# A change to a kernel

A Trainium2 kernel in Tile. Each change is traced through the code before it is run; then its result is given, and at the end why.

## The inputs

From the reference program:

~~~python
D_MODEL = 1024
BATCH = 1
SEQ = 512
DEPTH = 1
CHUNK = 64
HEAD_DIM = 64
N_HEADS_SB = 4
N_HEADS_CH = 8
CONV_CH = 256
CONV_WIDTH = 3
N_PREV_CHUNKS = 8
BAND = (N_PREV_CHUNKS + 1) * CHUNK
REL_CLIP = 128
Q_BLOCK = 128
D_SB = N_HEADS_SB * HEAD_DIM
D_CH = N_HEADS_CH * HEAD_DIM
D_MIX = D_SB + D_CH + CONV_CH
D_IN = 3 * D_SB + 3 * D_CH + 3 * CONV_CH
N_OUT_GROUPS = D_MIX // HEAD_DIM
D_FF = ((8 * D_MODEL // 3 + 255) // 256) * 256
EPS = 1e-6
CONV_CH_2 = D_MODEL
CONV_WIDTH_2 = 31
N_Q_HEADS = 16
N_KV_HEADS = 2
GROUP = N_Q_HEADS // N_KV_HEADS
ATTN_W = N_Q_HEADS * HEAD_DIM
KV_W = N_KV_HEADS * HEAD_DIM
WINDOW = 128
BLOCK = 128
ROPE_THETA = 10000.0
PEER_HEADS = 8
N_KEYS = 128
N_EXPERTS = N_KEYS * N_KEYS
PEER_DKEY = 256
PEER_DHALF = PEER_DKEY // 2
PEER_TOPK = 16
PEER_CHUNK = 128
IN_COLS = 2 * CONV_CH_2 + ATTN_W + 2 * KV_W + 2 * D_MODEL
NEG = -1e30
_drawn_inputs = setup_inputs
def setup_inputs(seed=0):
    out = dict(first_inputs(seed))
    for name, value in second_inputs(seed + 1).items():
        if name != "x":
            out[name + "_2"] = value
    return out
def setup_inputs(seed=0):
    import zlib
    import numpy as np
    out = dict(_drawn_inputs(seed))
    spreads = {}
    factors = {'q_norm_w': 4.404,
     'k_norm_w': 5.506,
     'out_norm_w': 3.567,
     'ffn_norm_w': 4.873,
     'norm1_g_2': 8.0,
     'b_in_2': 8.0,
     'conv_b_2': 64.0,
     'conv_ln_g_2': 64.0,
     'conv_ln_b_2': 64.0,
     'attn_sinks_2': 200.0,
     'norm2_g_2': 64.0,
     'final_g_2': 23.037}
    for name, (base, spread) in spreads.items():
        noise = np.random.default_rng([zlib.crc32(name.encode()), seed]).standard_normal(out[name].shape)
        drawn = base * np.exp(spread * noise) if base else spread * noise
        out[name] = __import__('jax').numpy.asarray(drawn.astype(out[name].dtype))
    for name, factor in factors.items():
        out[name] = (out[name] * factor).astype(out[name].dtype)
    return out
~~~

## The kernel

This version passes the check below. Parts that the changes do not touch are left out, as marked.

~~~python
import math
from itertools import chain
from contextlib import ExitStack
import numpy as np
import concourse.bass as bass
import concourse.tile as tile
from concourse import mybir
F32 = mybir.dt.float32
F32R = mybir.dt.float32r
BF16 = mybir.dt.bfloat16
I32 = mybir.dt.int32
U32 = mybir.dt.uint32
AF = mybir.ActivationFunctionType
ALU = mybir.AluOpType
AX = mybir.AxisListType
PSUM = bass.MemoryType.PSUM
DRAM = bass.MemoryType.DRAM
P = 128
T = 512
D = 1024
KT = 8
NB = 4
EPS = 1e-6
NEG = -1e30
NFF = 22
NOCT = 16
TBB = 5
TUNE = dict(l1=5, sb=2, l2=5, z1=3.5, zk=0.0, w1=3.0, s1=6.0, sk=0.003, p1=3.0, stag=1.0, s2=4.0, p2=2.8, r1=2.5, r2=5.0,
            o2=3.0, cv=1.0, cg=1.7, g=3.0, gy=6.0)
SEQ1 = "v012a3gggggg"
GSP = (2, 4, 6, 8)
CVG = (1, 3, 5)
PRE1 = ((0, 3, 4, 1, 2), (6, 5), (7,))
TC = 16
NTC = T // TC
NRES = 2
VORD = list(range(NOCT - 1, NOCT - 1 - NRES, -1)) + list(range(NOCT - NRES))
PAR = {}
_n = 0
for _name, _w in (("attn_norm", 8), ("out_norm", 8), ("ffn_norm", 8), ("qn", 1), ("kn", 1), ("cw1", 6),
                  ("norm1", 8), ("b_in", 42), ("cw2", 248), ("cb2", 8), ("ln_g", 8), ("ln_b", 8),
                  ("norm2", 8), ("final", 8), ("inv", 1), ("sinks", 16), ("bv", 128), ("rbc", 8)):
    PAR[_name] = (_n, _w)
    _n += _w
NPAR = _n
U_GLU = 24 + 8 + 66
NU_BASE = U_GLU + 42 + 24 + 16
class Merge:
    def __init__(self, **width):
        self.t = 0.0
        self.width = width
        self.active = []
        self.queue = {k: [] for k in width}
    def spawn(self, lane, gen):
        self.queue[lane].append(gen)
        self.fill(lane)
    def fill(self, lane):
        while self.queue[lane] and sum(e[2] == lane for e in self.active) < self.width[lane]:
            self.active.append([self.t, self.queue[lane].pop(0), lane])
    def side(self, lanes=None):
        s = min((e for e in self.active if lanes is None or e[2] in lanes), key=lambda e: e[0])
        self.t = max(self.t, s[0])
        try:
            cost, gap = next(s[1])
        except StopIteration:
            self.active.remove(s)
            self.fill(s[2])
            return
        self.t += cost
        s[0] = self.t + gap
    def drain(self, lanes):
        while any(e[2] in lanes for e in self.active):
            self.side()
    def run(self, gen):
        out = []
        def top():
            out.append((yield from gen))
        for cost in top():
            if isinstance(cost, tuple):
                self.drain(cost)
                continue
            if callable(cost):
                while not cost():
                    self.side()
                continue
            self.t += cost
            while self.active and min(e[0] for e in self.active) <= self.t:
                self.side()
        return out[0]
def body(tc, a, upto=None, auto=False):
    nc = tc.nc
    V, S, G, PE = nc.vector, nc.scalar, nc.gpsimd, nc.tensor
    with ExitStack() as ctx:
        if not auto:
            ctx.enter_context(tc.manual_schedule())
        def mkpool(stack, name, **k):
            return stack.enter_context(tc.tile_pool(name=name, bufs=1, **k))
        cst = mkpool(ctx, "cst")
        wp = mkpool(ctx, "wp")
        hx = mkpool(ctx, "hx")
        ap = mkpool(ctx, "ap")
        def slot(name, dt=F32):
            return ap.tile([P, KT, T], dt, tag="slot", name=name, bufs=2)
        dr = mkpool(ctx, "dr", space=DRAM)
        preload = lambda i: nc.scalar.preload_act_table_set(i)
        xT = cst.tile([P, KT, T], F32, name="xT")
        x_in = a["x_t"].rearrange("p (k t) -> p k t", k=KT)
        par = cst.tile([P, NPAR], F32, name="par")
        nc.scalar.dma_start(par, a["par"])
        nc.sync.dma_start(xT[:, 0:2], x_in[:, 0:2])
        def pc(name, i=0, n=1):
            c = PAR[name][0] + i
            return par[:, c:c + n]
        ones = cst.tile([P, P], F32, name="ones")
        V.memset(ones, 1.0)
        nones = cst.tile([P, P], F32, name="nones")
        V.memset(nones, -1.0)
        half = cst.tile([P, 64], F32, name="half")
        V.memset(half, -0.5)
        ident = cst.tile([P, P], F32, name="ident")
        G.affine_select(ident, ones, pattern=[[1, P]], base=0, channel_multiplier=-1,
                        compare_op=ALU.is_equal, fill=0.0)
        ntri = cst.tile([P, P], F32, name="ntri")
        G.affine_select(ntri, nones, pattern=[[-1, P]], base=0, channel_multiplier=1,
                        compare_op=ALU.is_ge, fill=0.0)
        AHEAD = 2
        NU = NU_BASE + 256
# ... lines 128 to 130 left out
        def src(i):
            if i < NU_BASE:
                return a["w"], i // 2
            i -= NU_BASE
            return (a["u"], i // 2) if i < 128 else (a["v"], (i - 128) // 2)
        def feed(upto_unit):
            upto_unit = min(upto_unit, NU)
            while st["split"] < upto_unit:
                i = st["split"]
                while st["dma"] < min(i + 3, NU):
                    j = st["dma"]
                    t, n = src(j)
                    raws[j // 2] = wp.tile([P, 2, D], F32, tag="raw", name=f"raw{j}", bufs=2)
                    pr_ = t[n].rearrange("p (u c) -> p u c", u=2)
                    if j == 0:
                        for e in range(2):
                            nc.sync.dma_start(raws[0][:, e], pr_[:, e])
                            nc.sync.dma_start(xT[:, 2 + 3 * e:5 + 3 * e], x_in[:, 2 + 3 * e:5 + 3 * e])
                    else:
                        nc.sync.dma_start(raws[j // 2], pr_)
                    st["dma"] += 2
                r = raws[i // 2][:, i % 2, :]
                hi = wp.tile([P, D], F32R, tag="whi", name=f"w{i}h", bufs=3)
                lo = wp.tile([P, D], F32R, tag="wlo", name=f"w{i}l", bufs=3)
# ... lines 155 to 158 left out
        def unit(ahead=AHEAD):
            i = st["use"]
            feed(i + 1 + ahead)
            st["use"] += 1
            return parts.pop(i)
        prod_n = [0]
        cur = [None]
        def prod():
            if prod_n[0] % 8 == 0:
                cur[0] = unit()
            c = (prod_n[0] % 8) * P
            prod_n[0] += 1
            return cur[0][0][:, c:c + P], cur[0][1][:, c:c + P]
        def mm3(out, lh, ll, rh, rl, first, last):
            PE.matmul(out, lh, rl, start=first, stop=False)
            PE.matmul(out, ll, rh, start=False, stop=False)
            PE.matmul(out, lh, rh, start=False, stop=last)
        pps = ExitStack()
        ctx.enter_context(pps)
        psm = mkpool(pps, "psm", space=PSUM)
        ph = ExitStack()
        ctx.enter_context(ph)
        wk = mkpool(ph, "wk")
        NT2 = 48
        def t2(name, dt=F32):
            return wk.tile([P, T], dt, tag="t2", name=name, bufs=NT2)
        def pmm(name):
            return psm.tile([P, T], F32, tag="ps", name=name, bufs=8)
        psd = pmm
        def linear(hs, name):
            o = pmm(name)
            n = len(hs)
            for k in range(n):
                lh, ll = prod()
                mm3(o, lh, ll, hs[k][0], hs[k][1], k == 0, k == n - 1)
                yield 0.65
            return o
        def split(src, name, scale=None, lo_eng=V):
            h, l = t2(name + "h", F32R), t2(name + "l", F32R)
            if scale is None:
                S.activation(h, src, AF.Copy)
                lo_eng.tensor_tensor(l, src, h.bitcast(F32), ALU.subtract)
            else:
                S.activation(h, src, AF.Copy, scale=scale)
                lo_eng.scalar_tensor_tensor(l, src, scale, h.bitcast(F32), ALU.mult, ALU.subtract)
            return h, l
        def sumsq(acc, xk, k, name, E=V):
            if k == 0:
                acc = hx.tile([P, T], F32, tag="acc", name=name + "acc")
                S.activation(acc, xk, AF.Square)
            else:
                sq = t2(f"{name}sq{k}")
                S.activation(sq, xk, AF.Square)
                E.tensor_tensor(acc, acc, sq, ALU.add)
            return acc
        def rms_steps(acc, name, out, gap=0.0):
            yield 0, gap
            s_ = psd(name + "st")
            for b in range(NB):
                PE.matmul(s_[:, b:b + 1], acc[:, b * P:(b + 1) * P], ones[:, 0:1], start=True, stop=True)
            v = hx.tile([P, 2, NB], F32, tag="r4", name=name + "v", bufs=2)
            V.tensor_scalar(v[:, 0], s_[:, :NB], 1.0 / D, EPS, ALU.mult, ALU.add)
            G.tensor_tensor(v[:, 1], v[:, 0], half[:, :NB], ALU.pow)
            yield 0.3, 1.6
            rb = psd(name + "rb")
            for b in range(NB):
                PE.transpose(rb[:, b * P:(b + 1) * P], v[:, 1, b:b + 1].to_broadcast([P, P]), ident)
            r = hx.tile([P, T], F32, tag="rt", name=name + "r", bufs=1)
            S.activation(r, rb, AF.Copy)
            out[:] = [v[:, 1], r]
            yield 0.9, 0.6
        def norm_in(k, wname, nxt):
            if k == 0:
                cur_n[:] = [slot(wname + "h", F32R), slot(wname + "l", F32R)]
            h, l = cur_n[0][:, k], cur_n[1][:, k]
            S.activation(h, xT[:, k, :], AF.Copy, scale=pc(wname, k))
            V.scalar_tensor_tensor(l, xT[:, k, :], pc(wname, k), h.bitcast(F32), ALU.mult, ALU.subtract)
            nxt.append((h, l))
        cur_n = []
        preload("natural_log_exp_and_others")
        tn = TUNE
        mg = Merge(at=tn["l1"], sb=tn["sb"], ln=1, cv=1, cg=1, ls=1, oh=1)
        run = mg.run
        y_tok = [t2(f"y{k}").rearrange("p (b d) -> p b d", b=NB) for k in range(KT)]
        ys = [None] * KT
        def group_norm(g):
            yg = y_tok[g // 2][:, :, (g % 2) * 64:(g % 2) * 64 + 64]
            sq = wk.tile([P, NB, 64], F32, tag="gsq", name=f"gsq{g}", bufs=1)
            S.activation(sq, yg, AF.Square)
            s_ = wk.tile([P, 3, NB], F32, tag="gst", name=f"gst{g}", bufs=4)
            V.tensor_reduce(s_[:, 0], sq, axis=AX.X, op=ALU.add)
            V.tensor_scalar(s_[:, 1], s_[:, 0], 1.0 / 64, EPS, ALU.mult, ALU.add)
            G.tensor_tensor(s_[:, 2], s_[:, 1], half[:, :NB], ALU.pow)
            V.tensor_tensor(yg, yg, s_[:, 2][:, :, None].to_broadcast([P, NB, 64]), ALU.mult)
        def y_transpose(k):
            pt = psd(f"yT{k}")
            for b in range(NB):
                PE.transpose(pt[:, b * P:(b + 1) * P], y_tok[k][:, b, :], ident)
            ys[k] = split(pt, f"ys{k}", scale=pc("out_norm", k))
        Q = {}
        def sb_head(h):
            q, k = Q[f"qa{h // 2}"], Q[f"ka{h // 2}"]
            rows = slice((h % 2) * 64, (h % 2) * 64 + 64)
            wts = {}
            carry = None
            for kb in (3, 2, 1, 0):
                c0 = kb * P
                n = T - c0
                z = psd(f"z{h}{kb}")
                zz = z[:, c0:]
                PE.matmul(zz, k[rows, c0:c0 + P], q[rows, c0:], start=True, stop=True)
                ab = t2(f"ab{h}{kb}")
                S.activation(ab[:, c0:], zz, AF.Abs)
                S.activation(ab[:, c0:], ab[:, c0:], AF.Exp, scale=-1.0)
                S.activation(ab[:, c0:], ab[:, c0:], AF.Ln, bias=1.0)
                sp = t2(f"sp{h}{kb}")
                V.scalar_tensor_tensor(sp[:, c0:], zz, 0.0, ab[:, c0:], ALU.max, ALU.add)
                G.affine_select(sp[:, c0:c0 + P], sp[:, c0:c0 + P], pattern=[[1, P]], base=0,
                                channel_multiplier=-1, compare_op=ALU.is_gt, fill=0.0)
                yield n * 0.00167, tn["z1"] + n * tn["zk"]
                PE.matmul(zz, ntri, sp[:, c0:], start=False, stop=True, skip_group_check=True)
                if carry is not None:
                    PE.matmul(z[:, c0 + P:], nones, carry[:, c0 + P:], start=False, stop=True,
                              skip_group_check=True)
                w = t2(f"w{h}{kb}")
                S.activation(w[:, c0:], zz, AF.Exp)
# ... lines 285 to 287 left out
                if kb:
                    if carry is not None:
                        V.tensor_tensor(sp[:, c0 + P:], sp[:, c0 + P:], carry[:, c0 + P:], ALU.add)
                    carry = sp
                yield n * 0.003, tn["w1"]
            yield 0, 1.0
            o = psd(f"osb{h}")
# ... lines 295 to 306 left out
        def load_tb(h):
            if h < 8:
                tbs[h] = wk.tile([P, 256], F32, tag="tb", name=f"tb{h}", bufs=TBB)
                nc.sync.dma_start(tbs[h], a["tb"][h])
                G.memset(tbs[h][0:64, 192:256], NEG)
        def ch_head(h):
            q, k = qb_t[h // 2], kb_t[h // 2]
            rows = slice((h % 2) * 64, (h % 2) * 64 + 64)
            yield 0, tn["stag"] * (h % 2)
            tb = tbs.pop(h)
            sm = wk.tile([P, 2, NB], F32, tag="sm", name=f"sm{h}", bufs=5)
            for qb in range(NB):
# ... lines 319 to 328 left out
                m = wk.tile([P, 1], F32, tag="m", name=f"m{h}{qb}", bufs=8)
                V.tensor_reduce(m, s[:, :nk], axis=AX.X, op=ALU.max, negate=True)
                S.activation(s[:, :nk], s[:, :nk], AF.Exp, bias=m, accum_out=sm[:, 0, qb:qb + 1])
                yield nk * 0.00167, tn["s1"] + nk * tn["sk"]
                pt = psd(f"pt{h}{qb}")
                for kb in range(qb + 1):
                    PE.transpose(pt[:, kb * P:(kb + 1) * P], s[:, kb * P:(kb + 1) * P], ident)
                pT = t2(f"pT{h}{qb}")
                if qb % 2:
                    S.activation(pT[:, :nk], pt[:, :nk], AF.Copy)
                else:
                    V.tensor_copy(pT[:, :nk], pt[:, :nk])
                yield nk * 0.00167, tn["p1"]
                o = psd(f"och{h}{qb}")
                for kb in range(qb + 1):
# ... lines 344 to 351 left out
            if h % 2:
                yield 0, tn["gy"]
                y_transpose(2 + h // 2)
                yield 0.9, 0
        def conv_side(c, ac):
            yield 0, 6.0
            pt = psd(f"cvt{c}")
            for b in range(NB):
                PE.transpose(pt[:, b * P:(b + 1) * P], ac[:, b * P:(b + 1) * P], ident)
            V.tensor_copy(y_tok[6 + c], pt.rearrange("p (b d) -> p b d", b=NB))
            group_norm(12 + 2 * c)
            group_norm(13 + 2 * c)
            yield 0.9, tn["gy"]
            y_transpose(6 + c)
            yield 0.9, 0
# ... lines 367 to 371 left out
        rr = []
        mg.spawn("ln", rms_steps(acc, "n1", rr, 4.0))
        va = [t2(f"va{i}").rearrange("p (b c) -> p b c", b=2) for i in range(2)]
        qb_t, kb_t, vb = [], [], []
        qkr = wk.tile([P, 2, 8, NB], F32, name="qkr")
        qkw = cst.tile([P, 1], F32, name="qkw")
        V.tensor_tensor(qkw, pc("qn"), pc("kn"), ALU.mult)
        bsel = wk.tile([P, 2], F32, name="bsel")
# ... lines 380 to 395 left out
        def qk_stat(s, i, sq):
# ... lines 397 to 400 left out
            tmp = wk.tile([P, NB, 2], F32, tag="qkv", name=f"qkv{s}{i}", bufs=2)
# ... lines 402 to 416 left out
        def qk_pair(i, sqs):
            yield from qk_stat(0, i, sqs[0])
            yield from qk_stat(1, i, sqs[1])
            for h in (2 * i, 2 * i + 1):
                mg.spawn("at", ch_head(h))
        def block1():
# ... lines 423 to 425 left out
            for x in SEQ1:
                if x == "a":
                    for i, n in enumerate(("qa0", "qa1", "ka0", "ka1")):
                        o = yield from linear(hs, n)
                        if first:
                            yield ("ln",)
                            first = False
                        Q[n] = t2(n)
                        V.scalar_tensor_tensor(Q[n], o, 0.125 if i < 2 else 1.0, rr[1], ALU.mult, ALU.mult)
                    for b, o in enumerate((yield from v_proj(256, "va", hs))):
                        S.activation(va[b // 2][:, b % 2, :], o[:, :256], AF.Copy, scale=rr[0][:, b:b + 1])
                    for h in range(4):
                        mg.spawn("sb", sb_head(h))
                elif x == "v":
                    for b, o in enumerate((yield from v_proj(512, "vb", hs))):
                        if first:
                            yield ("ln",)
                            first = False
                        t = t2(f"vb{b}")
                        S.activation(t, o, AF.Copy, scale=rr[0][:, b:b + 1])
                        vb.append(t)
                elif x in "0123":
# ... lines 448 to 452 left out
                    for s in range(2):
                        o = yield from linear(hs, f"qkb{s}{i}")
                        if first:
                            yield ("ln",)
                            first = False
                        t = t2(f"qk{s}{i}")
# ... lines 459 to 464 left out
                        sqs.append(sq)
                    mg.spawn("ln", qk_pair(i, sqs))
                else:
                    i = len(gs)
                    o = yield from linear(hs, f"g{i}")
# ... lines 470 to 484 left out
                    V.tensor_tensor(ac, ac, gs[c], ALU.mult)
                    mg.spawn("cv", conv_side(c, ac))
            gs.clear()
            npre = 3
            us = [unit(0) for _ in range(npre)]
            pre = [pmm(f"wo{m}") for m in range(npre)]
            for ks in PRE1:
                for k in ks:
                    if ks is PRE1[-1]:
                        yield ("at", "sb", "ln", "cv")
                    yield lambda k=k: ys[k] is not None
                for m in range(npre):
                    for k in ks:
                        c = slice(k * P, (k + 1) * P)
                        mm3(pre[m], us[m][0][:, c], us[m][1][:, c], ys[k][0], ys[k][1], k == PRE1[0][0], k == PRE1[-1][-1])
                        yield 0.65
            us = hs = None
            feed(st["use"] + 2)
            acc = yield from residual(ys, "wo", "ffn_norm", fs, pre)
            ys[:] = [None] * KT
            return acc
        def residual(hs, name, wname, nxt, pre=()):
            acc = None
            for m in range(KT):
                o = pre[m] if m < len(pre) else (yield from linear(hs, f"{name}{m}"))
                V.tensor_tensor(xT[:, m, :], xT[:, m, :], o, ALU.add)
                norm_in(m, wname, nxt)
                acc = sumsq(acc, xT[:, m, :], m, name)
            return acc
        def dump(ts):
            for k in range(KT):
                nc.sync.dma_start(a["dbg"].rearrange("p (k t) -> p k t", k=KT)[:, k], ts[k])
        fs = []
        acc = run(block1())
        if upto == "x1":
            return dump([xT[:, k] for k in range(KT)])
        mg.spawn("ln", rms_steps(acc, "n2", rr, 2.0))
        hid, ns = [], []
        def ffn():
            for i in range(NFF):
                og = yield from linear(fs, f"gate{i}")
                if i == 0:
                    yield ("ln",)
                ou = yield from linear(fs, f"up{i}")
                g_, u_ = t2(f"sg{i}"), t2(f"su{i}")
# ... lines 530 to 533 left out
                hid.append(split(g_, f"hid{i}", lo_eng=G))
            fs.clear()
            return (yield from residual(hid, "down", "norm1", ns))
        cos_t = wk.tile([P, T], F32, name="cos_t")
        sin_t = wk.tile([P, T], F32, name="sin_t")
        hpi = wk.tile([P, 1], F32, name="hpi")
        V.memset(hpi, math.pi / 2)
        def rope_tables():
            pi_ = wk.tile([P, T], I32, tag="t2", name="posi", bufs=NT2)
# ... lines 543 to 548 left out
            c1 = 6.28125
            c2 = float(np.float32(np.floor((2 * math.pi - c1) * 2.0 ** 21) / 2.0 ** 21))
            c3 = float(np.float32(2 * math.pi - c1 - c2))
            for c in (c1, c2, c3):
                V.scalar_tensor_tensor(ang, kf, -c, ang, ALU.mult, ALU.add)
# ... lines 554 to 557 left out
            yield 0, 0
        preload("silu_and_others")
        mg.spawn("at", rope_tables())
        acc = run(ffn())
        hid.clear()
        if upto == "x2":
            return dump([xT[:, k] for k in range(KT)])
        perm = wk.tile([P, P], F32, name="perm")
        V.memset(perm, 0.0)
        for g in range(2):
            c = 64 * g
            V.tensor_scalar(perm[:, c:c + 32], ident[:, c + 32:c + 64], -1.0, None, ALU.mult)
            V.tensor_copy(perm[:, c + 32:c + 64], ident[:, c:c + 32])
        identb = wk.tile([P, P], BF16, name="identb")
        V.tensor_copy(identb, ident)
        band = wk.tile([P, 2, 4 * P], BF16, name="band")
        zb = wk.tile([P, P], BF16, name="zb")
        V.memset(zb, 0.0)
        for c in range(8):
            blk = band[:, c // 4, (c % 4) * P:(c % 4 + 1) * P]
            if c == 0:
                V.memset(blk, NEG)
            elif c % 2 == 0:
                G.affine_select(blk, zb, pattern=[[1, P]], base=0, channel_multiplier=-1,
                                compare_op=ALU.is_gt, fill=NEG)
            else:
                G.affine_select(blk, zb, pattern=[[-1, P]], base=0, channel_multiplier=1,
                                compare_op=ALU.is_ge, fill=NEG)
        nsk = wk.tile([P, 16], F32, name="nsk")
        V.tensor_scalar(nsk, pc("sinks", 0, 16), -1.0, None, ALU.mult)
        onesd = wk.tile([P, P], F32, name="onesd")
        V.memset(onesd, 1.0 / D)
        mg.spawn("ln", rms_steps(acc, "n3", rr, 2.0))
        cys, s1 = [None] * KT, {}
        def conv31(i, u):
            E, e = (G, "g") if i in CVG else (V, "v")
            acc = t2(f"cy{i}")
            w = lambda j: pc("cw2", i * 31 + j)
            E.tensor_scalar(acc, u, w(30), pc("cb2", i), ALU.mult, ALU.add)
            for s in range(1, 31):
                if E is V:
                    V.scalar_tensor_tensor(acc[:, s:], u[:, :T - s], w(30 - s), acc[:, s:], ALU.mult, ALU.add)
                    yield 0, tn["cv"]
                else:
                    t = t2(f"cvt{i}{s}")
                    S.activation(t[:, s:], u[:, :T - s], AF.Copy, scale=w(30 - s))
                    G.tensor_tensor(acc[:, s:], acc[:, s:], t[:, s:], ALU.add)
                    yield 0, tn["cg"]
            cys[i] = acc
            if e in s1:
                E.tensor_tensor(s1[e], s1[e], acc, ALU.add)
            else:
                s1[e] = t2("s1" + e)
                E.tensor_copy(s1[e], acc)
            yield 0, 0.6
        cs = []
        def layer_norm():
            V.tensor_tensor(s1["v"], s1["v"], s1["g"], ALU.add)
            yield 0, 8.0
            mup = psd("mu")
            PE.matmul(mup, onesd, s1["v"], start=True, stop=True)
            mu = s1["g"]
            S.activation(mu, mup, AF.Copy)
            yield 0.9, 0.5
            acc = None
            for i in range(KT):
                (V, G)[i % 2].tensor_tensor(cys[i], cys[i], mu, ALU.subtract)
                acc = sumsq(acc, cys[i], i, "ln")
                yield 0, 0.8
            lr = []
            yield from rms_steps(acc, "ln", lr, 6.0)
            for i in range(KT):
                V.scalar_tensor_tensor(cys[i], cys[i], pc("ln_g", i), lr[1], ALU.mult, ALU.mult)
                S.activation(cys[i], cys[i], AF.Silu, bias=pc("ln_b", i))
                cs.append(split(cys[i], f"cs{i}", lo_eng=(V, G)[i % 2]))
                yield 0, 1.2
            s1.clear()
            cys.clear()
        kt2, v2, q2 = [], [], [None] * KT
        def rope(t, name, put):
            yield 0, tn["r1"]
            rot = psd(name + "rot")
            PE.matmul(rot, perm, t, start=True, stop=True)
            t_ = t2(name + "r")
            G.tensor_tensor(t_, t, cos_t, ALU.mult)
            V.tensor_tensor(t, rot, sin_t, ALU.mult)
            G.tensor_tensor(t_, t_, t, ALU.add)
            put(t_)
            yield 0.9, tn["r2"]
        os_ = [None] * KT
        def swa(i):
            q, k = q2[i], kt2[0]
            oq = t2(f"oq{i}")
            for n, (pr, e) in enumerate(((0, 0), (0, 1), (1, 0), (1, 1))):
                rows = slice(e * 64, e * 64 + 64)
                head = 2 * i + e
                sc = psd(f"w{i}{n}")
                sv = sc.rearrange("p (b k) -> p b k", b=2)
                PE.matmul(sc, identb, band[:, pr], start=True, stop=False, skip_group_check=True)
                for b in range(2):
                    qb = 2 * pr + b
                    k0 = max(qb - 1, 0) * P
                    PE.matmul(sv[:, b, (P if qb == 0 else 0):], q[rows, qb * P:(qb + 1) * P],
                              k[rows, k0:(qb + 1) * P], start=False, stop=True, skip_group_check=True)
                m = wk.tile([P, 6, 2], F32, tag="m2", name=f"m2{i}{n}", bufs=8)
                sink = nsk[:, head:head + 1].to_broadcast([P, 2])
                V.tensor_reduce(m[:, 0], sv, axis=AX.X, op=ALU.max, negate=True)
                V.scalar_tensor_tensor(m[:, 1], m[:, 0], 0.125, sink, ALU.mult, ALU.min)
                V.tensor_tensor(m[:, 2], m[:, 1], sink, ALU.subtract)
                S.activation(m[:, 3], m[:, 2], AF.Exp)
                s = t2(f"p{i}{n}")
                for b in range(2):
                    S.activation(s[:, b * 256:b * 256 + 256], sv[:, b], AF.Exp, scale=0.125, bias=m[:, 1, b:b + 1],
                                 accum_out=m[:, 4, b:b + 1])
                V.tensor_tensor(m[:, 5], m[:, 3], m[:, 4], ALU.add)
                V.reciprocal(m[:, 5], m[:, 5])
                yield 1.1, tn["s2"]
                pt = psd(f"pt2{i}{n}")
                c0 = P if pr == 0 else 0
                for c in range(c0 // P, 4):
                    PE.transpose(pt[:, c * P:(c + 1) * P], s[:, c * P:(c + 1) * P], ident)
                pT = t2(f"pT2{i}{n}")
                if e:
                    S.activation(pT[:, c0:], pt[:, c0:], AF.Copy)
                else:
                    V.tensor_copy(pT[:, c0:], pt[:, c0:])
                yield 0.86, tn["p2"]
                o = psd(f"o2{i}{n}")
                for b in range(2):
                    qb = 2 * pr + b
# ... lines 688 to 690 left out
                                  v2[qb - 1 + c][:, e * 64:(e + 1) * 64], start=c == cs_[0], stop=c == 1)
                V.tensor_tensor(oq.rearrange("p (b e d) -> p b e d", b=NB, e=2)[:, 2 * pr:2 * pr + 2, e],
                                o[:, :P].rearrange("p (b d) -> p b d", b=2),
                                m[:, 5][:, :, None].to_broadcast([P, 2, 64]), ALU.mult)
                yield 0.86, 0.3
            yield 0, tn["o2"]
            pt = psd(f"oT{i}")
            for b in range(NB):
                PE.transpose(pt[:, b * P:(b + 1) * P], oq[:, b * P:(b + 1) * P], ident)
            os_[i] = split(pt, f"os{i}")
            q2[i] = None
            yield 0.9, 0
        def block2():
            mg.width["at"] = tn["l2"]
            o = yield from linear(ns, "k2")
            yield ("ln",)
            kr = t2("kr")
            V.tensor_tensor(kr, o, rr[1], ALU.mult)
            S.activation(kr, kr, AF.Identity, bias=pc("b_in", 24))
            mg.spawn("at", rope(kr, "k2", kt2.append))
            vt = t2("v2")
            for b, o in enumerate((yield from v_proj(128, "v2", ns))):
                V.scalar_tensor_tensor(vt[:, b * P:(b + 1) * P], o[:, :P], rr[0][:, b:b + 1], pc("bv", 0, P),
                                       ALU.mult, ALU.add)
                v2.append(vt[:, b * P:(b + 1) * P])
            gates_ = []
            def some(upto_):
                while len(gates_) < upto_:
                    i = len(gates_)
                    n, base = (("ga", 34), ("gc", 26))[i // 8]
                    o = yield from linear(ns, f"{n}{i % 8}")
                    t = t2(f"{n}{i % 8}")
                    V.tensor_tensor(t, o, rr[1], ALU.mult)
                    gates_.append((t, base + i % 8))
            for i2 in range(0, KT, 2):
                for i in (i2, i2 + 1):
                    o = yield from linear(ns, f"q2{i}")
                    t = t2(f"qr{i}")
                    V.tensor_tensor(t, o, rr[1], ALU.mult)
                    S.activation(t, t, AF.Identity, bias=pc("b_in", 16 + i))
                    def put(r, i=i):
                        q2[i] = r
                    mg.spawn("at", chain(rope(t, f"q2{i}", put), swa(i)))
                us = []
                for i in (i2, i2 + 1):
                    ov = yield from linear(ns, f"val{i}")
                    u = t2(f"u{i}")
                    V.tensor_tensor(u, ov, rr[1], ALU.mult)
                    og = yield from linear(ns, f"gl{i}")
                    sg = t2(f"sgl{i}")
                    V.tensor_tensor(sg, og, rr[1], ALU.mult)
                    us.append((u, sg))
                for i in (i2, i2 + 1):
                    u, sg = us[i - i2]
                    S.activation(sg, sg, AF.Sigmoid, bias=pc("b_in", 8 + i))
                    V.scalar_tensor_tensor(u, u, pc("b_in", i), sg, ALU.add, ALU.mult)
                    mg.spawn("cg" if i in CVG else "cv", conv31(i, u))
                yield from some(GSP[i2 // 2])
            yield from some(16)
            ns.clear()
            yield ("cv", "cg", "at")
            for t, c in gates_[:KT]:
                S.activation(t, t, AF.Sigmoid, bias=pc("b_in", c))
            ga, gc = [g[0] for g in gates_[:KT]], [g[0] for g in gates_[KT:]]
            mg.spawn("ln", layer_norm())
            for i in range(KT):
                o = yield from linear(os_, f"ao{i}")
                V.tensor_tensor(ga[i], ga[i], o, ALU.mult)
            os_.clear()
            yield ("ln",)
            for t, c in gates_[KT:]:
                S.activation(t, t, AF.Sigmoid, bias=pc("b_in", c))
            gates_.clear()
            ms = []
            for i in range(KT):
                oc = yield from linear(cs, f"co{i}")
                t = gc[i]
                V.tensor_tensor(t, t, oc, ALU.mult)
                V.tensor_tensor(t, t, ga[i], ALU.add)
                ga[i] = gc[i] = None
                ms.append(split(t, f"ms{i}"))
            cs.clear()
            return (yield from residual(ms, "wo2", "norm2", hp))
        hp = []
        acc = run(block2())
        if upto == "x3":
            return dump([xT[:, k] for k in range(KT)])
        cos_t = sin_t = None
        ph.close()
        ph = ExitStack()
        h2p = ExitStack()
        h2pool = mkpool(h2p, "h2p", side="right")
        wk = mkpool(ph, "wk2")
        NT2 = 8
        h2 = []
        def norm2():
            h2h = h2pool.tile([P, KT, T], F32R, name="h2h")
            h2l = h2pool.tile([P, KT, T], F32R, name="h2l")
            for k in range(KT):
                t = t2(f"h2n{k}")
                S.activation(t, xT[:, k, :], AF.Copy, scale=pc("norm2", k))
                G.tensor_tensor(t, t, rr[1], ALU.mult)
                S.activation(h2h[:, k], t, AF.Copy)
                G.tensor_tensor(h2l[:, k], t, h2h[:, k].bitcast(F32), ALU.subtract)
                h2.append((h2h[:, k], h2l[:, k]))
                yield 0, 4.0
        iota = wk.tile([P, P], F32, name="iota")
        G.iota(iota, pattern=[[1, P]], base=0, channel_multiplier=0, allow_small_or_imprecise_dtypes=True)
        stop_ = [wk.tile([P, 2, NB, 16], F32, name=f"stop{h}") for h in range(8)]
        itop_ = [wk.tile([P, 2, NB, 16], F32, name=f"itop{h}") for h in range(8)]
        iu = wk.tile([P, NB, 16], U32, name="iu")
        IJG = wk.tile([P, NB, 3, P], F32, name="IJG")
        def top16(vals, idx, x, n):
            V.max(vals[:, 0:8], x)
            V.max_index(idx[:, 0:8], vals[:, 0:8], x)
            V.match_replace(x, vals[:, 0:8], x, -3.0e38)
            V.max(vals[:, 8:16], x)
            V.max_index(idx[:, 8:16], vals[:, 8:16], x)
        def head_lists(h, qs):
            so, io = stop_[h], itop_[h]
            sk = wk.tile([P, 2, P], F32, tag="sk", name=f"skeys{h}", bufs=2)
            nc.sync.dma_start(sk, a["sk"].rearrange("p (l n) -> p l n", l=16)[:, 2 * h:2 * h + 2])
            yield 0, 3.0
            for c in range(2):
                s_ = psd(f"sk{h}{c}")
                for b in range(NB):
                    PE.matmul(s_[:, b * P:(b + 1) * P], qs[c][:, b * P:(b + 1) * P], sk[:, c, :],
                              start=True, stop=True)
                sc = t2(f"skc{h}{c}")
# ... lines 820 to 825 left out
        def head_best(h):
            so, io = stop_[h], itop_[h]
            best = wk.tile([P, 3, NB, 16], F32, tag="best", name=f"best{h}", bufs=2)
            pos = wk.tile([P, 2, NB, 16], U32, tag="pos", name=f"pos{h}", bufs=2)
# ... lines 830 to 836 left out
            ab = wk.tile([P, 2, NB, 16], F32, tag="pab", name=f"pab{h}", bufs=2)
# ... lines 838 to 856 left out
        g_dr = dr.tile([NOCT, P, NTC, 8, TC], F32, name="g_dr")
        a_dr = [dr.tile([P, 8, T], F32, name=f"a_dr{o}") for o in range(NOCT - NRES)]
        def gates():
            for b in range(NB):
# ... lines 861 to 864 left out
                ij = wk.tile([P, 3, P], F32, tag="ij", name=f"ij{b}", bufs=2)
                S.activation(ij, pt[:, :3 * P].rearrange("p (c t) -> p c t", c=3), AF.Copy)
                yield 0.7, 1.0
                def hots(t0):
                    v4 = lambda o: o.rearrange("p (t n) -> p t n", t=4)
                    o0, o1 = t2(f"oi{b}{t0}", F32R), t2(f"oj{b}{t0}")
                    V.tensor_tensor(v4(o0), iota[:, None, :].to_broadcast([P, 4, P]),
                                    ij[:, 0, t0:t0 + 4][:, :, None].to_broadcast([P, 4, P]), ALU.is_equal)
                    for t in range(4):
                        V.tensor_scalar(o1[:, t * P:(t + 1) * P], iota, ij[:, 1, t0 + t:t0 + t + 1],
                                        ij[:, 2, t0 + t:t0 + t + 1], ALU.is_equal, ALU.mult)
                    hl = wk.tile([P, 4, 2, P], F32R, tag="hl", name=f"hl{b}{t0}", bufs=3)
                    S.activation(hl[:, :, 0], v4(o1), AF.Copy)
                    return o0, v4(o1), hl
                def lows(o0, o1, hl):
                    V.tensor_tensor(hl[:, :, 1], o1, hl[:, :, 0].bitcast(F32), ALU.subtract)
# ... lines 881 to 883 left out
                for t0 in range(0, P, 4):
# ... lines 885 to 895 left out
                    if t0 % TC == 0:
                        stage = wk.tile([P, P, TC], F32, tag="stage", name=f"stage{b}{t0}", bufs=2)
# ... lines 898 to 902 left out
                    if t0 % TC == TC - 4:
                        n = (b * P + t0) // TC
                        nc.gpsimd.dma_start(g_dr[:, :, n].rearrange("o i j t -> i o j t"),
                                            stage.rearrange("p (o j) t -> p o j t", o=NOCT))
                    yield 0.43, tn["g"]
            yield 0, 0
        aocts = {}
        def peer_u():
            mg.spawn("ln", rms_steps(acc, "n4", rr, 2.0))
            for h in range(8):
                qs = []
                for c in range(2):
                    o = yield from linear(hp, f"pq{h}{c}")
                    if h + c == 0:
                        yield ("ln",)
                        mg.spawn("ln", norm2())
                    t = t2(f"pqs{h}{c}")
                    V.tensor_tensor(t, o, rr[1], ALU.mult)
                    qs.append(t)
                mg.spawn("ls", head_lists(h, qs))
            yield ("ln",)
            hp.clear()
            cur_n.clear()
            for h in range(8):
                mg.spawn("ls", head_best(h))
            mg.spawn("ls", gates())
            for o in range(NOCT):
# ... lines 930 to 936 left out
                if o < NOCT - NRES:
                    nc.scalar.dma_start(a_dr[o], ao)
                else:
                    aocts[o] = ao
        octs = {}
        def last_phase():
            nonlocal wk, ph, NT2
            ph.close()
            ph = ExitStack()
            ctx.enter_context(ph)
            wk = mkpool(ph, "wk3")
            NT2 = 12
            fetch_g(0)
        def fetch_g(n):
            if n < NOCT:
                go = wk.tile([P, NTC, 8, TC], F32, tag="goct", name=f"goct{n}", bufs=2)
                nc.sync.dma_start(go, g_dr[VORD[n]])
                octs[n] = go
        def fetch_a(n):
            if n < NOCT and VORD[n] not in aocts:
                aocts[VORD[n]] = slot(f"aocv{n}")
                nc.sync.dma_start(aocts[VORD[n]], a_dr[VORD[n]])
        run(peer_u())
        h2.clear()
        h2p.close()
        pps.close()
        psm = mkpool(ctx, "psm3", space=PSUM)
        psd = pmm = lambda name: psm.tile([P, T], F32, tag="acc", name=name, bufs=8)
        acc8 = [psm.tile([P, T], F32, tag="acc", name=f"acc{m}", bufs=8) for m in range(KT)]
        def weighted(n, j):
            ao, go = aocts[VORD[n]], octs[n]
            w = t2(f"wv{n}{j}")
            V.tensor_tensor(w.rearrange("p (c t) -> p c t", c=NTC),
                            ao[:, j].rearrange("p (c t) -> p c t", c=NTC), go[:, :, j, :], ALU.mult)
            return split(w, f"wv{n}{j}") + unit()
        def mix(m, q, first, last):
            wh, wl, vh, vl = q
            c = slice(m * P, (m + 1) * P)
            mm3(acc8[m], vh[:, c], vl[:, c], wh, wl, first, last)
        NLAST = 3
        for n in range(NOCT):
            fetch_g(n + 1)
            fetch_a(n + 1)
            for j in range(8 if n < NOCT - 1 else 8 - NLAST):
                q = weighted(n, j)
                for m in range(KT):
# ... lines 983 to 985 left out
        qs = [weighted(NOCT - 1, j) for j in range(8 - NLAST, 8)]
        sq = None
        for m in range(KT):
            for i, q in enumerate(qs):
                mix(m, q, False, i == NLAST - 1)
            V.tensor_tensor(xT[:, m, :], xT[:, m, :], acc8[m], ALU.add)
            sq = sumsq(sq, xT[:, m, :], m, "fin")
            S.activation(xT[:, m, :], xT[:, m, :], AF.Copy, scale=pc("final", m))
        acc8 = None
        for _ in rms_steps(sq, "fin", rr):
            pass
        out = a["out"].rearrange("p (k t) -> p k t", k=KT)
        for m in range(KT):
            (G if m % 3 == 2 else V).tensor_tensor(xT[:, m, :], xT[:, m, :], rr[1], ALU.mult)
            (nc.sync, nc.scalar)[m % 2].dma_start(out[:, m], xT[:, m, :])
def units_of(w):
    K, M = w.shape
    return list(w.reshape(K // P, P, M // P, P).transpose(2, 0, 1, 3).reshape(-1, 8, P, P)
                .transpose(0, 2, 1, 3).reshape(-1, P, 1024))
def units_nat(w):
    K, M = w.shape
    per = 1024 // M
    return list(w.reshape(K // (P * per), per, P, M).transpose(0, 2, 1, 3).reshape(-1, P, 1024))
def pair(us):
    return np.stack(us).reshape(-1, 2, P, 1024).transpose(0, 2, 1, 3).reshape(-1, P, 2048)
def col(v):
    return np.asarray(v).reshape(-1, P).T
def layout(inp):
    f = {k: np.asarray(v) for k, v in inp.items()}
    w1 = f["w_in"][0]
    us = []
    qb, kb, gb = units_of(w1[:, 768:1280]), units_of(w1[:, 1280:1792]), units_of(w1[:, 2304:3072])
    for x in SEQ1:
        if x == "a":
            us += units_of(w1[:, 0:512]) + units_nat(w1[:, 512:768])
        elif x == "v":
            us += units_nat(w1[:, 1792:2304])
        elif x == "g":
            us.append(gb.pop(0))
        else:
            us += [qb[int(x)], kb[int(x)]]
    us += units_of(f["w_out"][0])
    ga, up = units_of(f["w_gate"][0]), units_of(f["w_up"][0])
    for g, u in zip(ga, up):
        us += [g, u]
    us += units_of(f["w_down"][0])
    hperm = np.stack([np.arange(8), 8 + np.arange(8)], 1).reshape(-1)
    fperm = (hperm[:, None] * 64 + np.arange(64)).reshape(-1)
    w2, b2 = f["w_in_2"][0], f["b_in_2"][0]
    val, gate = units_of(w2[:, :1024]), units_of(w2[:, 1024:2048])
    us += units_of(w2[:, 3072:3200])
    us += units_nat(w2[:, 3200:3328])
    uq = units_of(w2[:, 2048:3072][:, fperm])
    gg = units_of(w2[:, 4352:5376]) + units_of(w2[:, 3328:4352])
    done = 0
    for i in range(0, 8, 2):
        us += [uq[i], uq[i + 1], val[i], gate[i], val[i + 1], gate[i + 1]] + gg[done:GSP[i // 2]]
        done = GSP[i // 2]
    us += gg[done:]
    us += units_of(f["w_attn_o_2"][0][fperm])
    us += units_of(f["w_conv_out_2"][0])
    us += units_of(f["w_out_2"][0])
    us += units_of(f["w_peer_q_2"][0])
    assert len(us) == NU_BASE
    par = np.zeros((P, NPAR), np.float32)
    def put(name, v):
        c, n = PAR[name]
        assert v.shape == (P, n), (name, v.shape)
        par[:, c:c + n] = v
    put("attn_norm", col(f["attn_norm_w"][0]))
    put("out_norm", col(f["out_norm_w"][0]))
    put("ffn_norm", col(f["ffn_norm_w"][0]))
    put("qn", np.tile(f["q_norm_w"][0], 2)[:, None])
    put("kn", np.tile(f["k_norm_w"][0], 2)[:, None])
    put("cw1", f["conv_w"][0].reshape(3, 2, P).transpose(2, 0, 1).reshape(P, 6))
    rb = f["rel_bias"][0]
    put("rbc", np.broadcast_to(rb[:, 256], (P, 8)))
    idx = np.minimum(256 + np.arange(P)[:, None] - np.arange(256)[None, :], 256)
    put("norm1", col(f["norm1_g_2"][0]))
    bq = b2[2048:3072][fperm]
    put("b_in", col(np.concatenate([b2[:2048], bq, b2[3072:]])))
    put("cw2", f["conv_w_2"][0].reshape(31, 8, P).transpose(2, 1, 0).reshape(P, 248))
    put("cb2", col(f["conv_b_2"][0]))
    put("ln_g", col(f["conv_ln_g_2"][0]))
    put("ln_b", col(f["conv_ln_b_2"][0]))
    put("norm2", col(f["norm2_g_2"][0]))
    put("final", col(f["final_g_2"]))
    inv = (10000.0 ** (-(np.arange(32) / 32))).astype(np.float32)
    put("inv", np.tile(inv, 4)[:, None])
    put("sinks", np.broadcast_to(f["attn_sinks_2"][0][hperm], (P, 16)))
    put("bv", np.broadcast_to(b2[3200:3328], (P, 128)))
    u = f["peer_u_2"][0].reshape(P, P, KT, P).transpose(1, 3, 2, 0).reshape(64, 2, P, 1024)
    v = f["peer_v_2"][0].reshape(P, P, D).transpose(1, 0, 2).reshape(NOCT, 8, P, 1024)
    v = v[VORD].reshape(64, 2, P, 1024)
    return dict(
        x_t=f["x"][0].T.reshape(KT, P, T).transpose(1, 0, 2).reshape(P, KT * T),
        w=pair(us), par=par, tb=rb[:, idx],
        u=u.transpose(0, 2, 1, 3).reshape(64, P, 2048), v=v.transpose(0, 2, 1, 3).reshape(64, P, 2048),
        sk=f["peer_sub_keys_2"][0].reshape(16, P, P).transpose(2, 0, 1).reshape(P, 2048),
        pos=f["positions_2"].reshape(1, T),
    )
def kernel(**inputs):
    import concourse.bacc as bacc
    from concourse.bass_utils import run_bass_kernel_spmd
    nc = bacc.Bacc("TRN2", target_bir_lowering=False, num_devices=1)
    arrays, aps = {}, {}
    for name, v in layout(inputs).items():
        v = np.ascontiguousarray(v)
        arrays[f"in_{name}"] = v
        aps[name] = nc.dram_tensor(f"in_{name}", v.shape, mybir.dt.from_np(v.dtype), kind="ExternalInput").ap()
    aps["out"] = nc.dram_tensor("out_t", (P, KT * T), F32, kind="ExternalOutput").ap()
    with tile.TileContext(nc) as tc:
        body(tc, aps)
    r = run_bass_kernel_spmd(nc, [arrays], core_ids=[0])
    got = r.results[0]["out_t"]
    return got.reshape(P, KT, T).transpose(2, 1, 0).reshape(1, T, D)
~~~

## The check

Each version is built for the chip and then run in the instruction-level simulator with its race detector on. The run must end, and the outputs must be finite and agree with the reference within bounds. A version can fail by a data race, a semaphore race, a deadlock, NaN or inf, wrong values, a read of memory that it has not written, or a refusal by the build. The simulator fills memory that was never written with NaN and refuses most reads of bytes that still belong to an earlier tile. Tile gives a tile its slot at its first write; tiles of one tag take their slots in the order in which the code first writes them, while other ready work may be reordered; a deadlock over slots is found when the kernel is built.

## Change 1, to the kernel above

~~~diff
--- before.py
+++ after.py
@@ -26,7 +26,7 @@
 NOCT = 16
 TBB = 5
 TUNE = dict(l1=5, sb=2, l2=5, z1=3.5, zk=0.0, w1=3.0, s1=6.0, sk=0.003, p1=3.0, stag=1.0, s2=4.0, p2=2.8, r1=2.5, r2=5.0,
-            o2=3.0, cv=1.0, cg=1.7, g=3.0, gy=6.0)
+            o2=3.0, np=6, ln=12.0, cv=1.0, cg=1.7, g=3.0, gy=6.0)
 SEQ1 = "v012a3gggggg"
 GSP = (2, 4, 6, 8)
 CVG = (1, 3, 5)
@@ -613,7 +613,7 @@
         cs = []
         def layer_norm():
             V.tensor_tensor(s1["v"], s1["v"], s1["g"], ALU.add)
-            yield 0, 8.0
+            yield 0, tn["ln"]
             mup = psd("mu")
             PE.matmul(mup, onesd, s1["v"], start=True, stop=True)
             mu = s1["g"]
@@ -746,18 +746,20 @@
                     V.scalar_tensor_tensor(u, u, pc("b_in", i), sg, ALU.add, ALU.mult)
                     mg.spawn("cg" if i in CVG else "cv", conv31(i, u))
                 yield from some(GSP[i2 // 2])
-            yield from some(16)
-            ns.clear()
+            yield from some(16 - tn["np"])
             yield ("cv", "cg", "at")
             for t, c in gates_[:KT]:
                 S.activation(t, t, AF.Sigmoid, bias=pc("b_in", c))
-            ga, gc = [g[0] for g in gates_[:KT]], [g[0] for g in gates_[KT:]]
+            ga = [g[0] for g in gates_[:KT]]
             mg.spawn("ln", layer_norm())
             for i in range(KT):
                 o = yield from linear(os_, f"ao{i}")
                 V.tensor_tensor(ga[i], ga[i], o, ALU.mult)
             os_.clear()
+            yield from some(16)
+            ns.clear()
             yield ("ln",)
+            gc = [g[0] for g in gates_[KT:]]
             for t, c in gates_[KT:]:
                 S.activation(t, t, AF.Sigmoid, bias=pc("b_in", c))
             gates_.clear()
@@ -1041,8 +1043,10 @@
     for i in range(0, 8, 2):
         us += [uq[i], uq[i + 1], val[i], gate[i], val[i + 1], gate[i + 1]] + gg[done:GSP[i // 2]]
         done = GSP[i // 2]
-    us += gg[done:]
+    npost = TUNE["np"]
+    us += gg[done:16 - npost]
     us += units_of(f["w_attn_o_2"][0][fperm])
+    us += gg[16 - npost:]
     us += units_of(f["w_conv_out_2"][0])
     us += units_of(f["w_out_2"][0])
     us += units_of(f["w_peer_q_2"][0])
~~~

### Trace

1. The diff in order.
 - `TUNE` gains `np=6` and `ln=12.0`.
 - `layer_norm`'s first gap goes from 8.0 to `tn["ln"]`.
 - In `block2`, `some(16)` becomes `some(10)`. A second `some(16)` and `ns.clear()` move after the `ao` loop. `gc` is built after `yield ("ln",)`. This touches the `t2` slots of the late gates, `ns` (tag `slot`), and `rr[1]` (tag `rt`).
 - `layout` writes `gg[done:10]`, then the attention output units, then `gg[10:]`.

2. Are both constants visible? `tn = TUNE` stands before `layer_norm` and `block2`, and `layout` reads the module-level `TUNE["np"]`. The keyword `np` in `dict(...)` does not rebind numpy, and the lane called `ln` lives in `Merge.width`, not in `TUNE`.

3. Does the weight order match the consumption? After the `i2` loop 8 gates exist, because `GSP[3]` is 8. `some(10)` consumes gate units 8 and 9 (`gc0`, `gc1`), the `ao` loop takes eight units, and `some(16)` takes gates 10 to 15. `layout` emits 2, 8 and 6 units in that order, followed by `w_conv_out_2`. Each of these `linear` calls uses eight `prod()` calls, one unit. The total stays `NU_BASE`, so the streams agree.

4. Are the lists right? `gates_[:KT]` needs eight entries and ten are present. `gc` is now sliced after 16 exist, giving eight. The sigmoid loop over `gates_[KT:]` comes after that. No gate is skipped.

5. Do `t2` slots run out at 48? When `layer_norm` starts, the arrays include 10 gates, 16 tiles of `os_`, 8 of `cys` and 2 of `s1`, 36 against 42 before. The six late gates are written after the `ao` matmuls have consumed `os_`. This pressure falls, so it gives no new shortage.

6. Is `ns` still intact for the late gates? `ns` lies in the two `slot` tiles made by `norm_in` at the `down` residual. The next `slot` tiles come in the `wo2` residual, after `some(16)` and `ns.clear()`. These operands survive.

7. Is `rr[1]` still intact for the late gates? `some` executes `V.tensor_tensor(t, o, rr[1], ALU.mult)`. `rr` was filled by `rms_steps(acc, "n3", rr, 2.0)`, whose result is `hx.tile([P, T], F32, tag="rt", ..., bufs=1)`. `layer_norm` calls `rms_steps(acc, "ln", lr, 6.0)`, which makes another tile of tag `rt`. The separate list `lr` keeps the Python names apart, but there is one slot. Formerly every read of the n3 tile by `some` preceded the spawn of `layer_norm`. Now six reads may follow.

8. Which comes first in code order? Let the spawn be at time 0. Main stream: eight `ao` linears of 8 × 0.65 = 5.2 each, so 41.6 before the first late gate. Side stream: gap 12; then 0.9 and gap 0.5; eight gaps of 0.8, 6.4; gap 6 in `rms_steps`; then 0.3 and gap 1.6. That is about 27.7, plus at most small rounding to main steps. So `S.activation(r, rb, AF.Copy)` for `lnr` is written during roughly the sixth `ao` linear, well before `gc2`. Even if the stream were late, `yield ("ln",)` comes only after `some(16)`, so nothing holds it back.

9. What does the slot then require? `lnr`'s first write on ScalarE needs the only `rt` slot, released when every reader of the n3 tile is done, `gc2` to `gc7` included. Those readers are VectorE multiplies. Ahead of them in VectorE's order stands `V.scalar_tensor_tensor(cys[i], cys[i], pc("ln_g", i), lr[1], ...)`, which reads `lnr`. After 27.7 come 0.9 and gap 0.6, so the first such instruction is issued near 29, also before 41.6. The Trainium skill states that VectorE's queue is strict FIFO. With `tc.manual_schedule()` entered, the code's order is the engine order.

10. The cycle: ScalarE's copy into `lnr` waits for the `gc2` to `gc7` multiplies; those stand behind the `cys` scaling on VectorE; that scaling waits for the ScalarE copy. ScalarE's later work stalls too. Could `r4` add a second knot? It has `bufs=2`, and the late gates do not read `rr[0]`, so it does not.

11. Forecast: weights, lists and `t2` space hold. The moved reads of `rr[1]` keep the single `rt` slot occupied past its next owner's first write, and the merge times put that write about 14 units earlier. The slot cycle should be found at build, before any value exists, as a deadlock.

Verdict before the run: it deadlocks (chance of passing: 4 in 100).

### Result

The version deadlocked.

~~~text
DeadlockException: Deadlock detected!
Tile raw146_7861 (needed by I-7862, InstDMACopy from kernel.py::150) is waiting for a slot of tag 'raw' of pool 'wp' (bufs=2); all of that tag's slots are held by raw142_7672, raw144_7750.
Tile lnr_7767 (needed by I-7768, InstActivation from kernel.py::227) is waiting for a slot of tag 'rt' of pool 'hx' (bufs=1); all of that tag's slots are held by n3r_4874.
If the tiles on a line above must be live at the same time, raise bufs= for their tag or give some of them another tag.
  line 1101, in kernel: with tile.TileContext(nc) as tc:
~~~

## Trying a fix

Steps 7 to 10 found this: `lnr_7767` waits for the only `rt` slot, still held by `n3r_4874`, which `gc2` to `gc7` read. The `raw146` line is likely the stalled weight stream behind it. Both results must coexist; `t2` has room for `lnr`.

~~~diff
--- before.py
+++ after.py
@@ -224,5 +224,5 @@
             for b in range(NB):
                 PE.transpose(rb[:, b * P:(b + 1) * P], v[:, 1, b:b + 1].to_broadcast([P, P]), ident)
-            r = hx.tile([P, T], F32, tag="rt", name=name + "r", bufs=1)
+            r = t2(name + "r") if name == "ln" else hx.tile([P, T], F32, tag="rt", name=name + "r", bufs=1)
             S.activation(r, rb, AF.Copy)
             out[:] = [v[:, 1], r]
~~~

`lnr` no longer needs the slot of the n3 result, so the cycle through the late gates is gone. No pool grows. The `t2` count gains one tile, but six gates are not yet written while `os_` is live. Late gates follow the release of sixteen `os_` tiles. The remaining risk is another ordering knot between the `cs` splits, the late gates and the weight stream. Chance of passing: 88 in 100.

The patched version passed the check.

The run passed, so the patch cures the fault for the check: `lnr` and the n3 result can be live together, and the whole change stays. It gives up one of the 48 `t2` slots during `layer_norm`. The patched version was not run on a chip. That the `raw146` line is the stalled weight stream rests on left-out lines, and the try says likely.

## Why change 1 failed

One slot of a tag serves one tile at a time: the next tile's first write waits for the last use of the one before, and under `tc.manual_schedule()` each engine keeps the code's order. The rule comes from the message and the code. In the first kernel `some(16)` preceded `mg.spawn("ln", layer_norm())`, so every read of n3's `r` came before the next owner was written.

On a chip. The build stops while the instructions are being ordered, so no program exists and nothing reaches a chip.

The trace in hindsight. Steps 7 to 10 reached the cause. Step 8 is false in "plus at most small rounding" and "roughly the sixth `ao` linear". Side work resumes only at main steps of 0.65, so the copy comes at about 33.7, not 27.7, in the seventh linear. The printed `raw144_7750` agrees, since that tile is fetched as the seventh `ao` unit, 140, is taken. Step 9's "near 29" is likewise about 35.25. Step 8's 41.6 leaves out the side costs of 0.9, 0.3 and 0.9, so the first late gate's linear starts at about 43.7, and step 11's "about 14 units earlier" is about 10. The order holds, since the first late multiply ends that linear. Step 10 did not foresee the `raw` line. The patched version leaves these merge times as they are and passes, which bears out that the shared slot, and not the order of the writes alone, was at fault.

To carry over. When reads of a tile are moved past the start of a side generator, check whether that generator writes another tile of the same tag before those reads, with no slot of the tag free. If it does, check whether the moved reads, in their own engine's order or through what they wait for on another engine, stand behind that write.
